# A change to a kernel

A Trainium2 kernel in raw Bass. Each change is traced through the code before it is run; then its result is given, and at the end why.

## The inputs

From the reference program:

~~~python
D_MODEL = 1024
BATCH = 1
SEQ = 256
DEPTH = 1
EPS = 1e-6
GDN_HEADS = 4
GDN_DK = 128
GDN_DV = 128
CONV_K = 4
CHUNK = 64
SWA_HEADS = 8
SWA_DH = 64
DILATED_BRANCHES = ((128, 1), (512, 4), (2048, 16))
SWA_BLOCK = 128
REL_BUCKETS = 32
REL_MAX_DIST = 2048
N_EXPERTS = 32
TOP_K = 4
D_FF = D_MODEL
SWIGLU_LIMIT = 7.0
SWIGLU_ALPHA = 1.702
MOE_BLOCK = 256
IN_WIDTHS = (GDN_HEADS * GDN_DK, GDN_HEADS * GDN_DK, GDN_HEADS * GDN_DV, GDN_HEADS * GDN_DV,
             GDN_HEADS, GDN_HEADS, SWA_HEADS * SWA_DH, SWA_HEADS * SWA_DH, SWA_HEADS * SWA_DH)
IN_DIM = sum(IN_WIDTHS)
CONV_DIM = 2 * GDN_HEADS * GDN_DK + GDN_HEADS * GDN_DV
MIX_WIDTH = GDN_HEADS * GDN_DV + SWA_HEADS * SWA_DH
kernel_name = 'hymba_gdn_dilated_swa_moe'
_drawn_inputs = setup_inputs
def setup_inputs(seed: int = 0) -> dict:
    key = jax.random.key(seed)
    ks = jax.random.split(key, 18)
    f32 = jnp.float32
    L = DEPTH
    nrm = jax.random.normal
    dt = jnp.exp(jax.random.uniform(ks[5], (L, GDN_HEADS), f32, math.log(1e-3), math.log(1e-1)))
    return {
        'x': nrm(ks[0], (BATCH, SEQ, D_MODEL), f32),
        'norm1_w': 1.0 + 0.05 * nrm(ks[1], (L, D_MODEL), f32),
        'w_in': nrm(ks[2], (L, D_MODEL, IN_DIM), f32) * D_MODEL ** -0.5,
        'conv_w': nrm(ks[3], (L, CONV_K, CONV_DIM), f32) * CONV_K ** -0.5,
        'a_log': jnp.log(jax.random.uniform(ks[4], (L, GDN_HEADS), f32, 1.0, 16.0)),
        'dt_bias': dt + jnp.log(-jnp.expm1(-dt)),
        'gdn_norm_w': 1.0 + 0.05 * nrm(ks[6], (L, GDN_DV), f32),
        'q_norm_w': 1.0 + 0.05 * nrm(ks[7], (L, SWA_DH), f32),
        'k_norm_w': 1.0 + 0.05 * nrm(ks[8], (L, SWA_DH), f32),
        'rel_bias': 0.5 * nrm(ks[9], (REL_BUCKETS, SWA_HEADS), f32),
        'w_out': nrm(ks[10], (L, MIX_WIDTH, D_MODEL), f32) * MIX_WIDTH ** -0.5,
        'norm2_w': 1.0 + 0.05 * nrm(ks[11], (L, D_MODEL), f32),
        'w_router': nrm(ks[12], (L, D_MODEL, N_EXPERTS), f32) * D_MODEL ** -0.5,
        'b_router': 0.01 * nrm(ks[13], (L, N_EXPERTS), f32),
        'w_gate_up': nrm(ks[14], (L, N_EXPERTS, D_MODEL, 2 * D_FF), f32) * D_MODEL ** -0.5,
        'b_gate_up': 0.01 * nrm(ks[15], (L, N_EXPERTS, 2 * D_FF), f32),
        'w_down': nrm(ks[16], (L, N_EXPERTS, D_FF, D_MODEL), f32) * D_FF ** -0.5,
        'b_down': 0.01 * nrm(ks[17], (L, N_EXPERTS, D_MODEL), f32),
    }
def setup_inputs(seed=0):
    import zlib
    import numpy as np
    out = dict(_drawn_inputs(seed))
    spreads = {}
    factors = {'k_norm_w': 4.171, 'b_gate_up': 8.0, 'b_down': 8.0}
    for name, (base, spread) in spreads.items():
        noise = np.random.default_rng([zlib.crc32(name.encode()), seed]).standard_normal(out[name].shape)
        drawn = base * np.exp(spread * noise) if base else spread * noise
        out[name] = __import__('jax').numpy.asarray(drawn.astype(out[name].dtype))
    for name, factor in factors.items():
        out[name] = (out[name] * factor).astype(out[name].dtype)
    return out
~~~

## The kernel

This version passes the check below. Parts that the changes do not touch are left out, as marked.

~~~python
import math
from contextlib import ExitStack
import concourse.bass as bass
import numpy as np
from concourse import mybir
ALU = mybir.AluOpType
ACT = mybir.ActivationFunctionType
AX_X = mybir.AxisListType.X
F32 = mybir.dt.float32
I32 = mybir.dt.int32
U32 = mybir.dt.uint32
P = 128
EPS = 1e-6
HG, DK = 4, 128
# ... lines 15 to 19 left out
LIMIT, ALPHA = 7.0, 1.702
FINE_BLOCKS = 10
LATE_BLOCKS, LAST_ORDER = 20, 24
# ... lines 23 to 28 stand in the diff
LOWEST = 3e38
def distance_table(seq):
    dist = seq - 1 - np.arange(seq + P)
# ... lines 32 to 39 left out
    table[bucket, np.arange(seq + P)] = 1.0
    table[REL_BUCKETS] = np.where(held > 0, np.log(np.maximum(held, 1)), MASKED)
    return table
# ... lines 43 to 59 stand in the diff
def stage_counts(stages):
    n, out = 0, {}
    for kind, t, s in ORDER:
        if kind == "gdn":
# ... lines 64 to 66 left out
PE_DONE, DVE_DONE, ACT_DONE = (stage_counts(x) for x in (PE_STAGES, DVE_STAGES, ACT_STAGES))
GDN_SEQ = [(t, s) for kind, t, s in ORDER if kind == "gdn"]
# ... lines 69 to 72 left out
class Tally:
    def __init__(self, eng, sem):
        self.eng, self.sem, self.n = eng, sem, 0
    def mark(self, ins):
        ins.then_inc(self.sem, 1)
        self.n += 1
    def step(self, ins):
        self.mark(ins)
        self.eng.wait_ge(self.sem, self.n)
def hybrid_layer(nc, x, norm1_w, w_in, conv_w, a_log, dt_bias, gdn_norm_w, q_norm_w, k_norm_w,
                 rel_bias, w_out, norm2_w, w_router, b_router, w_gate_up, b_gate_up, w_down,
                 b_down, dist_table, out):
    S, D = x.shape[1], x.shape[2]
    T = S // P
    KT = D // P
    C_GDN = 3 * HG * DK
    C_GATE, C_BA = C_GDN, C_GDN + HG * DK
    C_SWA = C_BA + 2 * HG
    MAXB = N_EXP + (S * TOP_K - N_EXP) // SLOTS + 1
    assert T == 2 and D == 1024 and w_in.shape[2] == C_SWA + 3 * HS * DH
    NB_MAX = MAXB - 1
    TW = S + P
    with ExitStack() as ctx:
        def sb(name, shape, dt=F32):
            return ctx.enter_context(nc.sbuf_tensor(name, shape, dt))
        def sem(name):
            return ctx.enter_context(nc.semaphore(name))
        SLOT = 2048
        ZPAD, ZSWA, MATS = 12 * (S + 4), 3 * T * 512, 6 * 512
        store = sb("store", [P, 4 * SLOT + ZPAD + ZSWA + MATS + 12 * SLOT])
        REST = 4 * SLOT + ZPAD + ZSWA + MATS
        END = REST + 8 * SLOT
        SIDE = END + 2 * SLOT
# ... lines 106 to 117 left out
        gate = store[:, SIDE + SLOT:SIDE + SLOT + D].rearrange("p (t n) -> p t n", t=T)
# ... lines 119 to 121 left out
        ident = sb("ident", [P, P])
# ... lines 123 to 125 left out
        m_in, m_out, m_tri = (gate[:, 1, P * i:P * (i + 1)] for i in range(3))
# ... lines 127 to 130 left out
        gd = sb("gd", [P, 12, T, HG])
        wba = gate[:, 0, S:S + KT * N_EXP].rearrange("p (k n) -> p k n", k=KT)
# ... lines 133 to 146 left out
        hnT = conv[:, 0:HG].rearrange("p c s -> p (c s)").rearrange("p (k n) -> p k n", n=P)
        diag = [sc[:, t, 0:P] for t in range(T)]
        junk = bias[:].rearrange("p h s -> p (h s)").rearrange("p (t d) -> p t d", t=T)
        baT, fold = gate[:, 0, 0:S], nrm[:, 7, 16:16 + 2 * HG]
        mix_gdn, mix_swa = conv[:, HG:2 * HG], conv[:, 2 * HG:3 * HG]
        ug = arena1[:, 0, :].rearrange("p (t n) -> p t n", t=T)
        a1m = arena.rearrange("p (m n) -> p m n", n=512)
        zpm = store[:, 4 * SLOT:4 * SLOT + 6 * 512].rearrange("p (m n) -> p m n", n=512)
        MAT = [dict(N=mats[:, 3 * t + 0], L=mats[:, 3 * t + 1], A=mats[:, 3 * t + 2],
                    D=zpm[:, 3 * t + 0], E=zpm[:, 3 * t + 1], F=zpm[:, 3 * t + 2],
# ... lines 157 to 162 stand in the diff
        bgu = store[:, REST - 512:REST]
        cv = flow[:, 2 * T * D + 2 * SLOT:].rearrange("p (m n) -> p m n", n=512)
# ... lines 165 to 197 left out
        at = [left[t][:, 0:N_EXP] for t in range(T)]
        pos4 = nrm[:, 7, 8:16]
# ... lines 200 to 205 stand in the diff
        ld_win = [sem(f"ld_win{i}") for i in range(4)]
        ld_first = sem("ld_first")
        ld_wout, ld_wr, ld_moe = sem("ld_wout"), sem("ld_wr"), sem("ld_moe")
        ld_tile = [sem(f"ld_tile{i}") for i in range(6)]
# ... lines 210 to 216 stand in the diff
        dist_psum, dist_ready, cw_ready = (sem(n) for n in ("dist_psum", "dist_ready", "cw_ready"))
        z_psum, z_evac, ba_psum = sem("z_psum"), sem("z_evac"), sem("ba_psum")
# ... lines 219 to 222 left out
        swa_sq, swa_ss, swa_root, swa_normed = sem("swa_sq"), sem("swa_ss"), sem("swa_root"), sem("swa_normed")
        qkT_psum = sem("qkT_psum")
# ... lines 225 to 230 stand in the diff
            sem(n) for n in ("h_psum", "h_ready", "h_sq", "h_rstd", "hn_ready", "hT_psum", "hT_left", "hT_right"))
        lg_psum, lg_max, lg_exp, mask_ready, gates_ready, gT_psum, gT_ready = (
# ... lines 233 to 266 left out
        def heads(ap, h=HG):
            return ap.rearrange("p (h n) -> p h n", h=h)
        def wide(cols, n):
            return cols.unsqueeze(2).to_broadcast([cols.shape[0], cols.shape[1], n])
        def each_head(mask):
            return mask.unsqueeze(1).to_broadcast([P, HG, P])
# ... lines 273 to 282 left out
        def tile_dst(tile, odd=0):
            return store[:, bass.ds(slot_at(2 * tile, odd), 2 * SLOT)]
# ... lines 285 to 287 left out
        def half_dst(half, odd):
            return store[:, bass.ds(slot_at(4 * half, odd), 4 * SLOT)]
        side = tile_dst(3, 1)
        @block.sync
        def _(sp):
# ... lines 293 to 297 left out
            sp.wait_ge(consts, 1)
            sp.dma_start(wba[:, :, 0:2 * HG], win[:, :, C_BA:C_BA + 2 * HG]).then_inc(ld_ba, 16)
            sp.dma_start(dtab, dist_table).then_inc(ld_rel, 16)
            sp.dma_start(cw_rows, conv_w[0].rearrange("i (c p) -> (i c) p", p=P)).then_inc(ld_rel, 16)
            for j, c0 in enumerate(PIECES):
                if j == 0:
                    continue
# ... lines 305 to 307 left out
                if j == 3:
                    sp.wait_ge(dist_ready, 1)
                    sp.dma_start(fd_dram, fdist.unsqueeze(1).to_broadcast([HS, P, TW])).then_inc(st_dist, 16)
                if j == 4:
                    sp.wait_ge(st_dist, 16)
# ... lines 313 to 318 stand in the diff
            sp.wait_ge(ld_tile[2], 16)
            sp.dma_start(tile_dst(2, 1), expert_tile(slice(1, 2), 2)).then_inc(ld_tile[2], 16)
            sp.dma_start(extra[:, D:], expert_tile(slice(1, 2), 4)[:, D:]).then_inc(ld_extra, 16)
# ... lines 322 to 337 left out
            sp.wait_ge(gdn_dve, DVE_DONE[1, "N"])
# ... lines 339 to 346 left out
            def expert_of(b):
                return sp.value_load(nbl[0:1, bass.ds(b, 1)], min_val=0, max_val=N_EXP - 1)
            def load_down(m, e, off):
                for hf in range(2):
                    sp.wait_ge(wdn_used, 2 * m + (2 * off + hf - 1))
                    sp.dma_start(tile_dst(4 + hf), expert_tile(bass.ds(e, 1), 4 + hf)).then_inc(ld_tile[4 + hf], 16)
# ... lines 353 to 371 left out
            def load_block(m, e, e_next, down_at, whole, off=0, tiled=None):
                odd = sp.value_load(parity[0:1, bass.ds(m + (off + 1), 1)], min_val=0, max_val=1)
                for half in range(2):
                    if half == down_at:
                        load_down(m, e, off)
                    if whole:
                        sp.wait_ge(wgu_used, 4 * m + (4 * off + 2 * half - 2))
                        sp.wait_ge(ld_tile[2 * half], 16 * m + (16 * off + 16))
                        sp.dma_start(half_dst(half, odd), expert_half(bass.ds(e_next, 1), half)
                                     ).then_inc(ld_tile[2 * half], 16)
                        continue
                    for i in (2 * half, 2 * half + 1):
                        sp.wait_ge(wgu_used, 4 * m + (4 * off + i - 3))
                        sp.wait_ge(ld_tile[i], 16 * tiled if tiled and i % 2 else 16 * m + (16 * off + 16))
                        sp.dma_start(tile_dst(i, odd), expert_tile(bass.ds(e_next, 1), i)).then_inc(ld_tile[i], 16)
                if down_at == 2:
                    load_down(m, e, off)
            sp.wait_ge(consts, 20)
# ... lines 390 to 409 left out
            odd = sp.value_load(parity[0:1, bass.ds(three_less + 1, 1)], min_val=0, max_val=1)
            dst, src = [tile_dst(i, odd) for i in range(2)], [expert_tile(bass.ds(e_last, 1), 4 + i) for i in range(2)]
            sp.wait_ge(wgu_used, 4 * three_less + 6)
            for i, f in enumerate(END_PIECES):
                half, last = f // 4, (END_PIECES + (KT,))[i + 1] - f
                c = slice(f % 4 * D, (f % 4 + last) * D)
                sp.dma_start(dst[half][:, c], src[half][:, c]).then_inc(ld_end[i], 16)
# ... lines 417 to 422 left out
        def _(pool):
            c = Tally(pool, consts)
            c.mark(pool.memset(wba[:], 0.0))
            c.mark(pool.memset(ones[:], 1.0))
            c.mark(pool.memset(ident[:], 0.0))
# ... lines 428 to 432 left out
            c.mark(pool.affine_select(ident[:], ident[:], [[-1, P]], ALU.not_equal, 1.0, base=0,
                                      channel_multiplier=1))
            c.mark(pool.memset(zpad[:, :, 0:CONV_K - 1], 0.0))
            c.mark(pool.affine_select(ucum[:], ones[:], [[1, P]], ALU.is_ge, 0.0, base=0,
                                      channel_multiplier=-1))
            c.mark(pool.affine_select(ustr[:], ones[:], [[1, P]], ALU.is_gt, 0.0, base=0,
                                      channel_multiplier=-1))
            c.mark(pool.iota(iota_p[:], [[1, P]], base=0, channel_multiplier=0,
                             allow_small_or_imprecise_dtypes=True))
            c.mark(pool.iota(iota_b[:], [[1, MAXB]], base=0, channel_multiplier=0,
                             allow_small_or_imprecise_dtypes=True))
            c.mark(pool.iota(col[:, 8:9], [[0, 1]], base=0, channel_multiplier=1,
                             allow_small_or_imprecise_dtypes=True))
            c.mark(pool.iota(parity[:].rearrange("p (h o) -> p h o", o=2), [[0, MAXB // 2], [1, 2]], base=0,
                             channel_multiplier=0))
            c.step(pool.affine_select(m_out[:], m_out[:], [[-1, P]], ALU.is_gt, FAR, base=0,
                                      channel_multiplier=1))
            c.step(pool.affine_select(m_in[:].rearrange("p (b n) -> p b n", n=16),
                                      m_out[:].rearrange("p (b n) -> p b n", n=16),
                                      [[16, P // 16], [0, 16]], ALU.is_ge, FAR, base=15,
                                      channel_multiplier=-1))
            c.mark(pool.affine_select(m_out[:].rearrange("p (b n) -> p b n", n=16),
                                      m_out[:].rearrange("p (b n) -> p b n", n=16),
                                      [[-16, P // 16], [0, 16]], ALU.is_gt, FAR, base=-15,
# ... lines 457 to 462 stand in the diff
                if u < 2:
                    pool.wait_ge(l2_psum, u + 1)
# ... lines 465 to 470 left out
        def _(act):
# ... lines 472 to 474 left out
            act.wait_ge(consts, 1)
            st = Tally(act, act_step)
            act.wait_ge(consts, 8)
# ... lines 478 to 484 left out
            small = [(gd[:, 0, 0], a_log.to_broadcast([P, HG])),
                     (gd[:, 1, 0], dt_bias.to_broadcast([P, HG])),
# ... lines 487 to 491 left out
                     (brt[:], b_router.to_broadcast([P, N_EXP]))]
            act.wait_ge(ld_first, 16)
            for dst, src in small:
                act.dma_start(dst, src).then_inc(ld_small, 16)
            z = Tally(act, z_evac)
            def evac(u):
# ... lines 498 to 501 left out
                elif u <= 6:
                    act.wait_ge(consts, 10)
# ... lines 504 to 507 left out
                else:
                    z.mark(act.copy(gate[:, u - 13], src[:]))
            def flip(u):
                a, t = divmod(u, T)
                act.wait_ge(qkT_psum, u + 1)
                act.wait_ge(dec_dve, 2)
                z.mark(act.activation(qkT[:, a, :, t * P:(t + 1) * P],
                                      heads(bank[z_bank(f"f{u}")][:]), ACT.Copy,
                                      scale=col[:, 17 + a:18 + a]))
# ... lines 517 to 528 left out
            def decays(t):
                act.wait_ge(gap_ready, 2 + t)
                er.mark(act.activation(MAT[t]["N"], MAT[t]["N"], ACT.Exp, scale=-1.0))
                er.mark(act.activation(MAT[t]["L"], MAT[t]["L"], ACT.Exp, scale=-1.0))
                er.mark(act.activation(MAT[t]["A"], MAT[t]["A"], ACT.Exp))
# ... lines 534 to 572 left out
            gdn, pe_, pr = Tally(act, gdn_act), Tally(act, p_exp), Tally(act, pt_ready)
# ... lines 574 to 579 left out
            def h_left(t):
# ... lines 581 to 583 left out
                hl.mark(act.copy(hnT[:, 0:4], heads(bank[TURN_BANK[2 * t]][:])))
# ... lines 585 to 602 left out
            for kind, a, s in ORDER:
                if kind == "z":
                    evac(a)
                elif kind == "s":
                    act.wait_ge(z_evac, evacuated(14))
                    gs.mark(act.activation(gate[:], gate[:], ACT.Silu))
# ... lines 609 to 612 left out
                elif kind == "f":
                    flip(a)
                elif kind == "gdn":
                    m, X = MAT[a], bank[2 * a]
                    if s == "M":
                        act.wait_ge(gdn_dve, DVE_DONE[a, 12])
                        gdn.mark(act.activation(m["E"], m["D"], ACT.Square))
                    elif s == "N":
                        act.wait_ge(gdn_dve, DVE_DONE[a, "M"])
                        gdn.mark(act.activation(nrm[:, 6, 4 * a:4 * a + 4], nrm[:, 5, 4 * a:4 * a + 4],
# ... lines 623 to 629 stand in the diff
                    n = 4 if g < 2 else 2
                    act.wait_ge(s_max, g + 1)
                    for h in range(n):
# ... lines 633 to 644 left out
                elif kind == "G":
# ... lines 646 to 657 left out
            def window(b):
                at8 = act.value_load(win_at[0:1, bass.ds(b, 1)], min_val=0, max_val=KT * S * TOP_K)
                act.wait_ge(wgu_used, 4 * b)
                act.copy(xgT.rearrange("p (i h s) -> p i h s", i=4, h=2),
                         flow[:, bass.ds(at8, KT * SLOTS)].rearrange("p (s h i) -> p i h s", h=2, i=4)
                         ).then_inc(xgT_ready, 1)
            def output(b, src, dst=yb):
                act.wait_ge(wdn_used, 2 * b + 2)
                act.copy(dst, src[:]).then_inc(y_ready, 1)
# ... lines 667 to 715 left out
        def _(dve):
            st = Tally(dve, dve_step)
            Tally(dve, rel_one).mark(dve.memset(rel[REL_BUCKETS:REL_BUCKETS + 1, :], 1.0))
            dve.wait_ge(consts, 9)
            dg = Tally(dve, diag_ready)
            def rstd_diag(t):
                dve.wait_ge(x_sq, t + 1)
                st.step(dve.reciprocal(nrm[:, 1, 2 + t:3 + t], nrm[:, 1, t:t + 1]))
                dg.mark(dve.tensor_scalar(diag[t], ident[:], nrm[:, 1, 2 + t:3 + t], None, ALU.mult))
            xt = Tally(dve, xnT_ready)
            def turned_x(i):
                t, q = divmod(i, 2)
                dve.wait_ge(xT_psum, i + 1)
                xt.mark(dve.tensor_tensor(xnT[:, 4 * q:4 * q + 4, t * P:(t + 1) * P], heads(bank[i][:]),
# ... lines 730 to 736 left out
            dve.wait_ge(consts, 20)
# ... lines 738 to 748 left out
            ba = bank[3][:, 0:T * 2 * HG].rearrange("p (t n) -> p t n", t=T)
            st.mark(dve.tensor_scalar(gd[:, 4], ba[:, :, 0:HG], -1.0, None, ALU.mult))
            dd.mark(dve.tensor_tensor(gd[:, 3], ba[:, :, HG:2 * HG],
                                      gd[:, 1, 0].unsqueeze(1).to_broadcast([P, T, HG]), ALU.add))
            dd.mark(dve.tensor_scalar(col[:, 17:18], col[:, 17:18], DH ** -0.5, None, ALU.mult))
            cr, l2 = Tally(dve, conv_ready), Tally(dve, l2_done)
            def convolve(u):
# ... lines 756 to 759 left out
                for i in range(1, CONV_K):
                    for c in pair:
                        dve.wait_ge(dve_step, st.n - 1)
                        ins = dve.scalar_tensor_tensor(out=conv[:, c, :], in0=zpad[:, c, i:i + S],
                                                       scalar=cw[:, i, c:c + 1], in1=conv[:, c, :],
                                                       op0=ALU.mult, op1=ALU.add)
# ... lines 766 to 771 left out
            st.step(dve.scalar_tensor_tensor(out=gd[:, 3:5], in0=gd[:, 3:5], scalar=0.0, in1=gd[:, 10:12],
                                             op0=ALU.max, op1=ALU.add))
# ... lines 774 to 779 left out
            for t in range(T):
                for h in range(HG):
# ... lines 782 to 791 left out
            for t in range(T):
                dve.wait_ge(gcrow_psum, t + 1)
                for h in range(HG):
                    c, row = slice(h * P, (h + 1) * P), bank[t][:, h * P:(h + 1) * P]
                    dve.scalar_tensor_tensor(out=MAT[t]["N"][:, c], in0=row, scalar=gd[:, 11, t, h:h + 1],
                                             in1=m_in[:], op0=ALU.subtract, op1=ALU.max)
                    dve.scalar_tensor_tensor(out=MAT[t]["L"][:, c], in0=row, scalar=gd[:, 11, t, h:h + 1],
                                             in1=m_out[:], op0=ALU.subtract, op1=ALU.max)
                    last = dve.scalar_tensor_tensor(out=MAT[t]["A"][:, c], in0=row, scalar=gd[:, 5, t, h:h + 1],
# ... lines 801 to 812 left out
            gdn, ss, sn = Tally(dve, gdn_dve), Tally(dve, swa_ss), Tally(dve, swa_normed)
# ... lines 814 to 816 left out
            def h_add(t):
                for hf in range(2):
                    dve.wait_ge(h_psum, 2 * t + hf + 1)
                    v = hx[:, t, hf * 512:(hf + 1) * 512]
                    hr.mark(dve.tensor_tensor(v, bank[H_BANK[2 * t + hf]][:], v, ALU.add))
            def h_right(t):
                dve.wait_ge(hT_psum, 2 * t + 2)
                hrt.mark(dve.tensor_copy(hnT[:, 4:8], heads(bank[TURN_BANK[2 * t + 1]][:])))
            def router(t):
# ... lines 826 to 828 left out
                st.step(dve.scalar_tensor_tensor(out=lg[t][:, 0:N_EXP], in0=bank[4][:, 32 * t:32 * t + N_EXP],
                                                 scalar=nrm[:, 1, 2 + t:3 + t], in1=brt[:],
                                                 op0=ALU.mult, op1=ALU.add))
# ... lines 832 to 837 left out
            def place(t):
                dve.wait_ge(rank_psum, t + 1)
                st.step(dve.scalar_tensor_tensor(out=rm[t], in0=bank[7][:, 32 * t:32 * t + N_EXP], scalar=ABSENT,
                                                 in1=gone[t], op0=ALU.add, op1=ALU.add))
                sr.mark(dve.tensor_tensor(SEL[t].rearrange("p (b s) -> p b s", b=2),
                                          iota_p[:, 0:SLOTS].unsqueeze(1).to_broadcast([P, 2, SLOTS]),
                                          wide(rm[t][:, 0:2], SLOTS), ALU.is_equal))
            def shares(t):
                dve.wait_ge(lg_exp, t + 1)
                st.step(dve.tensor_tensor(share[t], ex[t], mask[t], ALU.mult))
# ... lines 848 to 853 stand in the diff
                    if 8 <= a <= 10:
                        u = a - 8
                        dve.wait_ge(swa_sq, u + 1)
                        ss.mark(dve.reduce_sum(nrm[:, 2, 8 * u:8 * u + 8], heads(sc[:, u % 2], HS), AX_X))
                    continue
                if kind == "n":
                    dve.wait_ge(swa_sq, 4)
                    ss.mark(dve.reduce_sum(nrm[:, 2, 24:32], heads(sc[:, 1], HS), AX_X))
                    dve.wait_ge(swa_root, 1)
                    st.step(dve.reciprocal(nrm[:, 3], nrm[:, 3]))
                    for u in range(2 * T):
                        sn.mark(dve.tensor_tensor(heads(zswa[:, u], HS), heads(zswa[:, u], HS),
# ... lines 866 to 871 stand in the diff
                    continue
                if kind == "H":
                    if a % 2:
                        h_right(a // 2)
                    continue
                if kind == "w":
                    dve.wait_ge(ld_wr, 16)
                    Tally(dve, wr_ready).mark(dve.tensor_tensor(wr, wr, wide(w12[:, KT:2 * KT], N_EXP), ALU.mult))
                    continue
                if kind == "G":
# ... lines 882 to 885 left out
                    continue
                if kind == "M":
                    place(a)
                    continue
                if kind == "gdn":
                    t, m = a, MAT[a]
                    X, Y, Z = bank[2 * t], bank[2 * t + 1], bank[4]
                    if s in PE_STAGES:
                        dve.wait_ge(gdn_psum, PE_DONE[t, s])
                    if s == 1:
                        dve.wait_ge(e_ready, 3 * (t + 1))
                        for k in "NL":
# ... lines 898 to 916 stand in the diff
                        st.step(dve.tensor_tensor(heads(m["I"]), heads(Y[:]), wide(gd[:, 10, t], P), ALU.mult))
                        gdn.mark(dve.tensor_tensor(m["H"], m["H"], m["I"], ALU.subtract))
                    elif s == 8:
                        st.step(dve.tensor_copy(m["F"], Y[:]))
                        gdn.mark(dve.tensor_copy(m["V"], Z[:]))
                    elif s == 9:
                        gdn.mark(dve.tensor_tensor(m["V"], Z[:], m["V"], ALU.add))
                    elif s == 10:
                        if t == 0:
                            st.mark(dve.tensor_tensor(heads(m["I"]), heads(Y[:]), wide(gd[:, 8, t], P), ALU.mult))
                        gdn.mark(dve.tensor_tensor(m["V"], X[:], m["V"], ALU.add))
                    elif s == 11:
                        gdn.mark(dve.tensor_tensor(m["V"], Y[:], m["V"], ALU.add))
                    elif s == 12:
                        if t == 0:
                            st.step(dve.tensor_copy(m["F"], Y[:]))
                            gdn.mark(dve.tensor_copy(m["D"], X[:]))
                        else:
                            st.step(dve.tensor_tensor(heads(m["F"]), heads(Y[:]), wide(gd[:, 7, t], P), ALU.mult))
                            gdn.mark(dve.tensor_tensor(m["D"], X[:], m["F"], ALU.add))
                    elif s == "M":
                        dve.wait_ge(gdn_act, ACT_DONE[t, "M"])
                        gdn.mark(dve.reduce_sum(nrm[:, 5, 4 * t:4 * t + 4], heads(m["E"]), AX_X))
                    elif s == "N":
                        dve.wait_ge(gdn_act, ACT_DONE[t, "N"])
                        dve.wait_ge(gsilu, 1)
                        st.step(dve.reciprocal(nrm[:, 6, 4 * t:4 * t + 4], nrm[:, 6, 4 * t:4 * t + 4]))
                        st.step(dve.tensor_tensor(heads(m["D"]), heads(m["D"]), wide(nrm[:, 6, 4 * t:4 * t + 4], P),
                                                  ALU.mult))
                        gdn.mark(dve.tensor_tensor(m["D"], m["D"], gate[:, t], ALU.mult))
                    elif s == 13:
                        gdn.mark(dve.tensor_scalar(mix_gdn[:, :, t * P:(t + 1) * P], heads(X[:]), col[:, 16:17],
                                                   None, ALU.mult))
                    continue
                g = a
                n = 4 if g < 2 else 2
                if kind == "S":
# ... lines 954 to 957 left out
                    for r in range(2):
# ... lines 959 to 961 left out
                        else:
                            o_ = heads(sc[:, g % 2], 4)[:, r:4:2, :]
                            i_ = swa_s[r][:, 0:S].rearrange("p (h j) -> p h j", h=2)
                            b_ = bias[:, 4 * g + r:4 * g + 4:2, P:2 * P]
                        st.step(dve.tensor_tensor(o_, i_, b_, ALU.add))
                    c0 = 8 * (g % 2)
                    st.step(dve.reduce_max(nrm[:, 4, c0:c0 + n], heads(sc[:, g % 2], n), AX_X))
                    sm.mark(dve.tensor_scalar(nrm[:, 4, c0:c0 + n], nrm[:, 4, c0:c0 + n], -1.0, None, ALU.mult))
                elif kind == "P":
# ... lines 971 to 974 left out
                    v = heads(sc[:, g % 2], n)
# ... lines 976 to 983 left out
            st.step(dve.reduce_sum(oh4[:, 0:N_EXP], ident[:].rearrange("p (c f) -> p f c", c=4), AX_X))
            dve.tensor_copy(oh_cur, oh4[:, 0:1].to_broadcast([P, SLOTS])).then_inc(oh_ready, 1)
# ... lines 986 to 991 left out
            def turned_rows(b, half):
                dve.wait_ge(xgT_psum, half + 1)
                fr[half].mark(dve.tensor_tensor((xgT_second if b else xgT).rearrange("p (i h s) -> p i h s", i=4, h=2)[:, :, half],
                                                heads(bank[FIRST_BANK[half]][:])[:, :, SLOTS * b:SLOTS * (b + 1)],
# ... lines 996 to 1011 left out
            def positions():
# ... lines 1013 to 1016 left out
                st.step(dve.scalar_tensor_tensor(out=jump, in0=bank[6][:, 128:128 + N_EXP], scalar=-float(SLOTS),
                                                 in1=win_of, op0=ALU.add, op1=ALU.subtract))
# ... lines 1019 to 1151 left out
        def _(pe):
            mm, tp = pe.matmul, pe.transpose
            pe.wait_ge(consts, 2)
# ... lines 1155 to 1167 left out
            pe.wait_ge(consts, 20)
# ... lines 1169 to 1186 left out
            def unit(u, ks=range(KT), cs=(0, 1)):
                if ks[0] or cs[0]:
                    dst = bank[z_bank(u)]
                elif u in LATE_UNITS:
                    take_shared(("z", u, None))
                    dst = bank[z_bank(u)]
                else:
                    dst = ring_bank(u)
# ... lines 1195 to 1226 left out
            pe.wait_ge(rel_one, 1)
# ... lines 1228 to 1244 left out
            for t in range(T):
                pe.wait_ge(ug_ready, HG * (t + 1))
# ... lines 1247 to 1262 left out
            gdn = Tally(pe, gdn_psum)
            sp_, pp, op = Tally(pe, s_psum), Tally(pe, pt_psum), Tally(pe, o_psum)
            kT = lambda t, h: conv[:, HG + h, t * P:(t + 1) * P]
            qT = lambda t, h: conv[:, h, t * P:(t + 1) * P]
            vT = lambda t, h: conv[:, 2 * HG + h, t * P:(t + 1) * P]
            hp = Tally(pe, h_psum)
            def project(i, ks):
                t, hf = divmod(i, 2)
                for k in ks:
                    lhsT = mix_gdn[:, k] if k < HG else mix_swa[:, k - HG]
                    last = mm(bank[H_BANK[i]][:], lhsT[:, t * P:(t + 1) * P],
                              wout[:, k, hf * 512:(hf + 1) * 512], start=k == HG, stop=k == HG - 1)
                return last
            def add_residual(t, hf):
                mm(bank[2 * t + hf][:], ident[:], hx[:, t, 512 * hf:512 * (hf + 1)], start=True, stop=False,
# ... lines 1278 to 1285 left out
            def turn(i):
                t, q = divmod(i, 2)
                pe.wait_ge(h_ready, i + 1)
                for k in range(4):
                    c = (4 * q + k) * P
                    ins = tp(bank[TURN_BANK[i]][:, k * P:(k + 1) * P], hx[:, t, c:c + P], ident[:])
# ... lines 1292 to 1316 left out
            for kind, a, s in ORDER:
                if kind in "yz":
# ... lines 1319 to 1325 left out
                    continue
                if kind == "H":
                    turn(a)
                    continue
                if kind == "L":
                    logits(a, 0)
                    logits(a, 1)
                    continue
# ... lines 1334 to 1340 stand in the diff
                    dst = ring_bank(f"f{a}")
                    for c in range(4):
                        ins = tp(dst[:, c * P:(c + 1) * P], zswa[:, a, c * P:(c + 1) * P], ident[:])
                    qt.mark(ins)
                    continue
                if kind == "W":
# ... lines 1347 to 1355 left out
                    ins = project(a, range(HG, KT))
                    if a == 3:
                        Tally(pe, w_used).mark(ins)
                    continue
                if kind == "X":
                    pe.wait_ge(gdn_dve, DVE_DONE[a // 2, 13])
                    hp.mark(project(a, range(HG)))
                    continue
                if kind == "gdn" and s not in PE_STAGES:
                    continue
                if kind == "gdn":
                    t, m = a, MAT[a]
                    X, Y, Z = bank[2 * t], bank[2 * t + 1], bank[4]
# ... lines 1369 to 1374 left out
                    if s == "K":
                        pe.wait_ge(gdn_dve, DVE_DONE[0, 12])
                    take_shared((kind, t, s))
                    def product(dst, lhsT, rhs, start=True, stop=True):
                        for h in range(HG):
                            c = slice(h * P, (h + 1) * P)
                            last = mm(dst[:, c], lhsT(h) if callable(lhsT) else lhsT[:, c],
                                      rhs(h) if callable(rhs) else rhs[:, c], start=start, stop=stop)
                        return last
                    def flip(dst, src):
                        for h in range(HG):
                            c = slice(h * P, (h + 1) * P)
                            last = tp(dst[:, c], src(h) if callable(src) else src[:, c], ident[:])
                        return last
                    kt, qt_, vt = (lambda h, f=f: f(t, h) for f in (kT, qT, vT))
                    if s == 1:
# ... lines 1391 to 1411 stand in the diff
                    elif s == "K":
                        ins = product(Y, kt, MAT[0]["F"])
                    elif s == 8:
                        product(X, m["D"], m["N"])
                        product(Y, m["N"], m["D"])
                        ins = product(Z, m["G"], m["H"])
                    elif s == 9:
                        product(X, m["E"], m["F"])
                        ins = product(Z, m["D"], m["V"])
                    elif s == 10:
                        if t == 0:
                            flip(Y, kt)
                        ins = product(X, m["F"], m["V"])
                    elif s == 11:
                        ins = product(Y, m["N"], m["V"])
                    elif s == 12:
                        product(X, m["A"], m["V"])
                        if t == 0:
                            ins = product(Y, m["I"], m["V"])
                        else:
                            ins = product(Y, qt_, MAT[0]["F"])
                    elif s == 13:
                        ins = flip(X, m["D"])
                    gdn.mark(ins)
                    continue
# ... lines 1437 to 1448 left out
                elif kind == "T":
                    pe.wait_ge(p_ready, g + 1)
                    take_shared((kind, g, None))
                    for c in range(4):
                        ins = tp(bank[7][:, c * P:(c + 1) * P], sc[:, g % 2, c * P:(c + 1) * P], ident[:])
# ... lines 1454 to 1474 left out
            hp.mark(project(3, range(2, HG)))
# ... lines 1476 to 1607 left out
            def down(b, half, last_at=None):
                last = last_at is not None
                dst, turned = (bank[5], actT_last) if last else (bank[7], actT)
# ... lines 1611 to 1735 left out
def kernel(**inputs):
# ... lines 1737 to 1747 left out
    shape = inputs["x"].shape
# ... lines 1749 to 1752 left out
~~~

## The check

Each version is built for the chip and then run in the instruction-level simulator with its race detector on. The run must end, and the outputs must be finite and agree with the reference within bounds. A version can fail by a data race, a semaphore race, a deadlock, NaN or inf, wrong values, a read of memory that it has not written, or a refusal by the build. The simulator fills memory that was never written with NaN and refuses most reads of bytes that still belong to an earlier tile.

## Change 1, to the kernel above

~~~diff
--- before.py
+++ after.py
@@ -23,6 +23,8 @@
 END_PIECES = (0, 2, 4, 6, 7)
 TABLE_BLOCK = 12
 SLOTS = 64
+FINE = 16
+BLOCKS = 64
 MASKED = -1e30
 FAR = 1e30
 ABSENT = 1024.0
@@ -43,17 +45,17 @@
 RING = [1, 0, *range(2, 12), "f0", "f1", "f2", "f3"]
 LATE_UNITS = {12: 4, 13: 7, 14: 4}
 def attention_order():
-    text = ("z7 01 11 y8 02 z8 y9 12 z9 y10 13 03 14 z10 04 y11 05 n0 z11 06 f0 f1 15 f2 f3 y12 S0 z12 07 P0 S1 "
-            "y13 z13 P1 08 T0 16 S2 09 O0 P2 17 T1 0A S3 O1 P3 0B y14 T2 0C 0M z14 1K s0 O2 S4 18 T3 P4 W0 O3 0N "
+    text = ("z7 01 11 y8 02 z8 y9 12 z9 y10 J0 z10 0E 1E n0 07 y11 17 z11 f0 f1 08 f2 f3 y12 S0 z12 09 P0 S1 "
+            "y13 0A z13 P1 T0 0B S2 O0 P2 T1 0C S3 y14 O1 P3 1K T2 0M z14 s0 O2 S4 18 T3 P4 W0 O3 0N "
             "19 T4 0D 1A S5 O4 1B W1 P5 T5 X0 1C O5 1M X1 w0 1N W2 A0 H0 H1 1D R0 L0 W3 G0 M0 X2")
-    names = {str(i): i for i in range(10)} | {"A": 10, "B": 11, "C": 12, "D": 13, "K": "K", "M": "M", "N": "N"}
+    names = {str(i): i for i in range(10)} | {"A": 10, "B": 11, "C": 12, "D": 13} | {c: c for c in "EKMN"}
     return [("gdn", int(w[0]), names[w[1]]) if w[0] in "01" else (w[0], int(w[1:]), None)
             for w in text.split()]
 ORDER = attention_order()
-PE_STAGES = {1, 2, 3, 4, 5, 6, 7, "K", 8, 9, 10, 11, 12, 13}
-DVE_STAGES = PE_STAGES | {"M", "N"}
-ACT_STAGES = {3, 4, 5, 7, 8, 9, "M", "N"}
-BANK4_STAGES = {2, 4, 5, 8, 9}
+PE_STAGES = {1, 2, 7, "K", 8, 9, 10, 11, 12, 13}
+DVE_STAGES = PE_STAGES | {"E", "M", "N"}
+ACT_STAGES = {7, 8, 9, "M", "N"}
+BANK4_STAGES = {2, 8, 9}
 BANK4 = [step for step in ORDER if (step[0] == "gdn" and step[2] in BANK4_STAGES)
          or (step[0] == "z" and LATE_UNITS.get(step[1]) == 4)]
 BANK7 = [step for step in ORDER if step[0] in "TO" or (step[0] == "z" and LATE_UNITS.get(step[1]) == 7)]
@@ -157,6 +159,11 @@
                     G=a1m[:, 2 * t], H=a1m[:, 2 * t + 1], I=zswa[:, t], V=zswa[:, 2 + t])
                for t in range(T)]
         cw_rows = mats[0:CONV_K * 12, 5, 0:P]
+        n_cols = MAT[0]["E"][:, 0:P].rearrange("p (g j) -> p g j", j=FINE)
+        n_sq, t_sq = (MAT[0]["F"][0:BLOCKS, FINE * FINE * i:FINE * FINE * (i + 1)] for i in range(2))
+        t_new = MAT[1]["E"][0:BLOCKS, 0:FINE * FINE]
+        t_cols = MAT[1]["F"][:, 0:P].rearrange("p (g i) -> p g i", i=FINE)
+        same_block = gate[:, 1, 3 * P:4 * P]
         fdist = pt[0:HS, 0, 0:TW]
         dtab = pt[0:REL_BUCKETS + 1, 1, 0:TW]
         wout = store[:, REST + 4 * SLOT:REST + 8 * SLOT].rearrange("p (k n) -> p k n", n=D)
@@ -200,6 +207,8 @@
         bank = [ctx.enter_context(nc.psum_tensor(f"bank{i}", [P, 512], F32)) for i in range(8)]
         swa_s = [bank[5], bank[6]]
         fd_dram = nc.dram_tensor("bias_by_distance", [HS, P, TW], F32, kind="Internal").ap()
+        n_dram = nc.dram_tensor("fine_blocks", [T * HG, P * FINE], F32, kind="Internal").ap()
+        t_dram = nc.dram_tensor("fine_inverses", [T * HG, P * FINE], F32, kind="Internal").ap()
         ld_x = [sem(f"ld_x{t}") for t in range(T)]
         ld_nrows, ld_w2p, ld_ba, ld_small, ld_rel = (
             sem(n) for n in ("ld_nrows", "ld_w2p", "ld_ba", "ld_small", "ld_rel"))
@@ -210,7 +219,7 @@
         ld_extra, ld_side = sem("ld_extra"), sem("ld_side")
         ld_end = [sem(f"ld_end{i}") for i in range(len(END_PIECES))]
         st_dist, ld_bias, st_out = sem("st_dist"), sem("ld_bias"), sem("st_out")
-        consts, rel_one = sem("consts"), sem("rel_one")
+        consts, rel_one, block_mask = sem("consts"), sem("rel_one"), sem("block_mask")
         dve_step, act_step, pool_step = sem("dve_step"), sem("act_step"), sem("pool_step")
         w12_psum, w12_ready, wr_ready = sem("w12_psum"), sem("w12_ready"), sem("wr_ready")
         x_sq, diag_ready, xT_psum, xnT_ready = sem("x_sq"), sem("diag_ready"), sem("xT_psum"), sem("xnT_ready")
@@ -225,6 +234,8 @@
         conv_ready, silu_ready, gsilu = sem("conv_ready"), sem("silu_ready"), sem("gsilu")
         l2_sq, l2_psum, l2_root, l2_done = sem("l2_sq"), sem("l2_psum"), sem("l2_root"), sem("l2_done")
         gdn_psum, gdn_dve, gdn_act = sem("gdn_psum"), sem("gdn_dve"), sem("gdn_act")
+        n_ready, st_n, ld_n, t_ready, st_t, ld_t = (
+            sem(n) for n in ("n_ready", "st_n", "ld_n", "t_ready", "st_t", "ld_t"))
         s_psum, s_max, p_exp, p_ready, pt_psum, pt_ready, o_psum, o_ready = (
             sem(n) for n in ("s_psum", "s_max", "p_exp", "p_ready", "pt_psum", "pt_ready", "o_psum", "o_ready"))
         h_psum, h_ready, h_sq, h_rstd, hn_ready, hT_psum, hT_left, hT_right = (
@@ -313,6 +324,18 @@
                     sp.dma_start(bias[:], bass.AP(fd_dram.tensor, S - 1 - P, [[TW - 1, P], [P * TW, HS], [1, S]])
                                  ).then_inc(ld_bias, 16)
                     sp.dma_start(wout, w_out[0].rearrange("(k p) n -> p k n", p=P)).then_inc(ld_wout, 16)
+            def by_column(dram):
+                return bass.AP(dram.tensor, 0, [[FINE, P], [P * FINE, T * HG], [1, FINE]])
+            def by_block(dram):
+                return bass.AP(dram.tensor, 0, [[FINE * FINE, BLOCKS], [1, FINE * FINE]])
+            sp.wait_ge(n_ready, T)
+            sp.dma_start(by_column(n_dram), n_cols).then_inc(st_n, 16)
+            sp.wait_ge(st_n, 16)
+            sp.dma_start(n_sq, by_block(n_dram)).then_inc(ld_n, 16)
+            sp.wait_ge(t_ready, 1)
+            sp.dma_start(by_block(t_dram), t_sq).then_inc(st_t, 16)
+            sp.wait_ge(st_t, 16)
+            sp.dma_start(t_cols, by_column(t_dram)).then_inc(ld_t, 16)
             for i in (3, 0, 1, 2):
                 sp.wait_ge(z_psum, 2 * (3 if i == 3 else 4 + i) + 3)
                 sp.dma_start(tile_dst(i), expert_tile(slice(0, 1), i)).then_inc(ld_tile[i], 16)
@@ -457,6 +480,13 @@
                                       channel_multiplier=1))
             c.mark(pool.affine_select(m_tri[:], m_tri[:], [[1, P]], ALU.is_ge, -FAR, base=0,
                                       channel_multiplier=-1))
+            sb_ = Tally(pool, block_mask)
+            blocks = same_block.rearrange("p (b n) -> p b n", n=FINE)
+            sb_.step(pool.memset(same_block, 1.0))
+            sb_.step(pool.affine_select(blocks, blocks, [[FINE, P // FINE], [0, FINE]], ALU.is_ge, 0.0,
+                                        base=FINE - 1, channel_multiplier=-1))
+            sb_.mark(pool.affine_select(blocks, blocks, [[-FINE, P // FINE], [0, FINE]], ALU.is_ge, 0.0, base=0,
+                                        channel_multiplier=1))
             sq = Tally(pool, swa_sq)
             for u in range(2 * T):
                 pool.wait_ge(z_evac, evacuated(u + 7))
@@ -623,7 +653,7 @@
                                                 ACT.Sqrt, bias=col[:, 0:1], scale=1.0 / DK))
                     elif s in ACT_STAGES:
                         act.wait_ge(gdn_psum, PE_DONE[a, s])
-                        dst = {3: "E", 4: "N", 5: "E", 7: "N", 8: "E", 9: "N"}[s]
+                        dst = {7: "N", 8: "E", 9: "N"}[s]
                         gdn.mark(act.copy(m[dst], X[:]))
                 elif kind == "S":
                     g = a
@@ -848,6 +878,22 @@
                 st.step(dve.reduce_sum(nrm[:, 7, 2 + t:3 + t], share[t], AX_X))
                 st.step(dve.reciprocal(nrm[:, 7, 4 + t:5 + t], nrm[:, 7, 2 + t:3 + t]))
                 st.step(dve.tensor_scalar(gates[t], share[t], nrm[:, 7, 4 + t:5 + t], None, ALU.mult))
+            nr = Tally(dve, n_ready)
+            n_of, t_of, new_of = (m.rearrange("q (a b) -> q a b", b=FINE) for m in (n_sq, t_sq, t_new))
+            def invert_blocks():
+                dve.wait_ge(ld_n, 16)
+                st.step(dve.tensor_copy(t_of, n_of.rearrange("q i c -> q c i")))
+                st.step(dve.memset(t_sq[:, 0:FINE * FINE:FINE + 1], 1.0))
+                for j in range(1, FINE - 1):
+                    shape = [BLOCKS, j, FINE - 1 - j]
+                    part = new_of[:, 0:j, j + 1:FINE]
+                    st.step(dve.tensor_tensor(part, n_of[:, j + 1:FINE, j].unsqueeze(1).to_broadcast(shape),
+                                              t_of[:, 0:j, j].unsqueeze(2).to_broadcast(shape), ALU.mult))
+                    ins = dve.tensor_tensor(t_of[:, 0:j, j + 1:FINE], t_of[:, 0:j, j + 1:FINE], part, ALU.add)
+                    if j < FINE - 2:
+                        st.step(ins)
+                    else:
+                        Tally(dve, t_ready).mark(ins)
             n_exp = 0
             for kind, a, s in ORDER:
                 if kind == "z":
@@ -866,6 +912,9 @@
                                                   wide(nrm[:, 3, 8 * u:8 * u + 8], DH), ALU.mult))
                     continue
                 if kind in "syfWXLTR":
+                    continue
+                if kind == "J":
+                    invert_blocks()
                     continue
                 if kind == "A":
                     h_add(a)
@@ -898,19 +947,19 @@
                             st.mark(dve.scalar_tensor_tensor(out=m[k], in0=X[:], scalar=-1.0, in1=m[k],
                                                              op0=ALU.mult, op1=ALU.mult))
                         gdn.mark(dve.tensor_tensor(m["A"], Y[:], m["A"], ALU.mult))
+                        dve.wait_ge(dve_step, st.n - 1)
+                        nr.mark(dve.reduce_sum(n_cols[:, HG * t:HG * (t + 1), :],
+                                               m["N"].rearrange("p (h b j) -> p h j b", h=HG, j=FINE), AX_X))
                     elif s == 2:
-                        st.step(dve.tensor_copy(m["D"], X[:]))
-                        st.step(dve.tensor_tensor(heads(m["G"]), heads(m["D"]), each_head(ident[:]), ALU.add))
                         gdn.mark(dve.tensor_tensor(heads(m["H"]), heads(Z[:]), wide(gd[:, 2, t], P), ALU.mult))
-                    elif s == 3:
-                        gdn.mark(dve.tensor_copy(m["F"], Y[:]))
-                    elif s == 4:
-                        st.step(dve.tensor_copy(m["D"], Y[:]))
-                        gdn.mark(dve.tensor_tensor(m["G"], Z[:], m["G"], ALU.add))
-                    elif s == 5:
-                        gdn.mark(dve.tensor_tensor(m["G"], Z[:], m["G"], ALU.add))
-                    elif s == 6:
-                        gdn.mark(dve.tensor_tensor(m["G"], X[:], m["G"], ALU.add))
+                    elif s == "E":
+                        dve.wait_ge(ld_t, 16)
+                        dve.wait_ge(block_mask, 3)
+                        gdn.mark(dve.tensor_tensor(
+                            m["G"].rearrange("p (h b i) -> p h b i", h=HG, i=FINE),
+                            t_cols[:, HG * t:HG * (t + 1), :].unsqueeze(2).to_broadcast([P, HG, P // FINE, FINE]),
+                            same_block.rearrange("p (b i) -> p b i", i=FINE).unsqueeze(1).to_broadcast(
+                                [P, HG, P // FINE, FINE]), ALU.mult))
                     elif s == 7:
                         gdn.mark(dve.tensor_copy(m["D"], Y[:]))
                     elif s == "K":
@@ -1334,7 +1383,7 @@
                 if kind == "M":
                     ranks(a)
                     continue
-                if kind in "snwARGP":
+                if kind in "snwARGPJ":
                     continue
                 if kind == "f":
                     pe.wait_ge(swa_normed, a + 1)
@@ -1391,21 +1440,8 @@
                         product(X, kt, kt)
                         ins = product(Y, kt, qt_)
                     elif s == 2:
-                        flip(X, m["N"])
                         pe.wait_ge(silu_ready, 6)
                         ins = flip(Z, vt)
-                    elif s == 3:
-                        product(X, m["D"], m["N"])
-                        ins = product(Y, m["N"], m["D"])
-                    elif s == 4:
-                        product(X, m["F"], m["E"])
-                        product(Y, m["E"], m["F"])
-                        ins = product(Z, m["E"], m["G"])
-                    elif s == 5:
-                        product(X, m["D"], m["N"])
-                        ins = product(Z, m["N"], m["G"])
-                    elif s == 6:
-                        ins = product(X, m["E"], m["G"])
                     elif s == 7:
                         product(X, m["G"], m["L"])
                         ins = product(Y, m["L"], m["G"])
~~~

### Trace

1. Hunks in the diff's order.
 - Constants `FINE = 16`, `BLOCKS = 64`.
 - `attention_order`: stages 3 to 6 go, "J" and "E" arrive, and 07, 08, 09, 0A, 0B, 0C, 17 and 1K move earlier. The stage sets and `BANK4_STAGES` shrink.
 - New views: `n_cols` in MAT[0] E, `n_sq` and `t_sq` in MAT[0] F, `t_new` in MAT[1] E, `t_cols` in MAT[1] F, `same_block` in gate tile 1, columns 384:512.
 - Two Internal DRAM tensors, [8, 2048] each.
 - New semaphores block_mask, n_ready, st_n, ld_n, t_ready, st_t, ld_t.
 - SP: four DMAs in a chain, ahead of the expert tiles.
 - Pool: three mask instructions.
 - ACT: copies for stages 3, 4, 5 removed.
 - DVE: `invert_blocks`, a reduction in stage 1, stage "E", stages 3 to 6 removed.
 - PE: skips "J", stages 3 to 6 and the flip of N removed.

2. Are the DRAM layouts consistent? `by_column` puts partition p, group g, j at 16p + 2048g + j. `by_block` reads block q at 256q. For g=1, p=17, j=3 the address is 2048 + 272 + 3 = 2323, which is block 9, row 1, column 3. There are 8 heads-by-tiles times 8 blocks, so 64 blocks. The largest address is 16*127 + 2048*7 + 15 = 16383, inside 16384. Both patterns agree and stay in bounds, and the SBUF side takes its partitions from dim 0.

3. Is the reduction legal and right? `m["N"].rearrange("p (h b j) -> p h j b")` is [128, 4, 16, 8], reduced over b into [128, 4, 16]. The `m_in` mask keeps one 16-column block per row, so the sum picks that block. Before it, N, L and A are marked. N's mark is older than L's, and `dve.wait_ge(dve_step, st.n - 1)` covers all dve_step marks but L's. N has completed.

4. Does the inversion compute the right thing? `t_of` starts as N transposed with a unit diagonal (offsets 0, 17, ..., 255: 16 elements).
 - j=1: part is [64, 1, 14], adding N[i,1]*T[1,0] to T[i,0].
 - j=7: part is [64, 7, 8].
 - j=14: part is [64, 14, 1], and the last add marks `t_ready`.
 - j=0 has no earlier column to update, so starting at 1 is sound.
 This is forward substitution for the inverse, stored as (c, i). The removed code seeded G with the transposed N plus identity, which is the same orientation. Every dependent operation is stepped.

5. Does the SP chain deadlock? `sp.wait_ge(n_ready, T)` needs DVE 01 and 11. The earlier piece loop's slot waits are left out. From the later tile waits `2 * (...) + 3` (9, 11, 13, 15), the last users of the four slots are pieces 3, 4, 5, 6. Loading piece 6 would then need a z_psum count around 7, which comes before unit 10. DVE at J waits `ld_n`, at 0E waits `ld_t`. PE meets its first dependence on E at 07, after z10. No cycle is seen in the printed lines.

6. Are the borrowed buffers free? `n_cols` is read by the store, then `st_n` is waited on. ACT next writes E[0] at stage 8, behind PE 08, which depends on 0E and so on `ld_t`. `t_sq` is stored before `st_t` is waited on, and F[0] is rewritten at DVE 08, after `ld_t`. `t_cols` is read by 1E on DVE and rewritten by DVE at 18. `t_new` belongs to DVE until 18. D, E and F lie over `zpad`, whose convolution readers on DVE precede stage 1. The visible lines give no conflict here.

7. Is `same_block` intact when read? Pool writes gate[:,1,384:512], and m_in, m_out and m_tri end at 384. DVE waits `block_mask` 3, where Pool steps two and marks the third. ACT overwrites gate[:,1] for unit 14, which PE issues after 0C, far behind 1E. It is intact.

8. The reordering needs its own check, since the matrices also borrow from `zswa`: `I=zswa[:, t], V=zswa[:, 2 + t]`. So V[0] is zswa[:,2] and V[1] is zswa[:,3]. The readers as attention data are the f steps: `ins = tp(dst[:, c * P:(c + 1) * P], zswa[:, a, c * P:(c + 1) * P], ident[:])`. Step f2 reads zswa[:,2], all 512 columns. I[0] is zswa[:,0], first written at 0A, after f0 on PE and ordered through PE's stage 10 mark.
 What about V[0]? Its first writer is DVE stage 8: `gdn.mark(dve.tensor_copy(m["V"], Z[:]))`. The old text had "f0 f1 15 f2 f3 ... 08", so PE had done f2 before it marked 08. The new text has "f0 f1 08 f2 f3", and 08 now precedes f2.

9. Follow both queues there.
 - PE: 08 products into X, Y, Z, `gdn.mark(ins)`, then f2: wait `swa_normed` 3, take a ring bank, four transposes of zswa[:,2].
 - DVE: `dve.wait_ge(gdn_psum, PE_DONE[0, 8])`, `st.step(dve.tensor_copy(m["F"], Y[:]))`, then the copy into V[0] = zswa[:,2].
 Does anything make that copy wait for f2? The f2 completion is signalled on `qkT_psum`, by `qt.mark(ins)`. The DVE branch for s == 8 is printed whole and waits on nothing but gdn_psum and its own dve_step. DVE skips "f" (`if kind in "syfWXLTR": continue`). The gdn_psum count at 08 is reached before f2 is issued, so it carries no order with f2.
 Does PE order f2 before DVE's write, or after it? `pe.wait_ge(swa_normed, a + 1)` refers to the normalisation at n0, before 07. The body of `ring_bank` is left out; the printed `evac` and `flip` release banks through `z_evac` on ACT, and nothing visible there orders f2 with DVE 08. Even a wait in it could only put f2 after the V write, which would then transpose Z's values in place of keys. Neither order comes from a semaphore that preserves the k tile.

10. Is the overlap real in memory? V[0] spans 512 fp32 on all 128 partitions, and f2's four transposes cover the same 512 columns. The write is a DVE SBUF write and the read a PE SBUF read, separate queues. The Trainium skill's architecture overview says engines run in parallel and synchronise only through semaphores. V[1] at 18 comes after f3, so only tile 2 is hit.

11. Remaining moves: 1K reads MAT[0] F after `DVE_DONE[0, 12]`. 0M's Square into E[0] comes after DVE 12. DVE_DONE is rebuilt from ORDER and includes "E". The multiply of stage E has 4-D operands [128, 4, 8, 16] with unit partition step, and nothing shown makes that illegal.

12. Weighing: the new inversion path holds in layout, arithmetic and waits. The moved stage 08 lets DVE overwrite zswa[:,2] while PE's f2 has yet to read it, with no wait between. This is present on every schedule as an unordered pair, and the race detector should report it before any wrong key values reach the output comparison. The forecast is a data race between DVE's V[0] write and PE's f2 transposes.

Verdict before the run: it fails with a data race (chance of passing: 4 in 100).

### Result

The version failed with a data race.

~~~text
RaceCondition: Single-core race (core 0)
WRITE(store) without proper synchronization with prior op READ(store) which is PE instruction #242, but this WRITE is only synchronized with PE instructions through #241.
Prior Instruction I-3074 :  PE Matmult wait:S[z_evac]>=12 out=[dt.float32@bank7_set:[[512, 128], [1, 128]]] in=[dt.float32@ident_set:[[128, 128], [1, 128]], dt.float32@store_set+12336:[[42032, 128], [1, 128]]] start_tensor_calc=True stop_tensor_calc=True is_transpose=True tile_size=(128, 128) tile_position=(0, 0) 
Current Instruction I-1935 : DVE TensorCopy wait:S[dve_step]>=85 out=[dt.float32@store_set+12336:[[42032, 128], [1, 512]]] in=[dt.float32@bank4_set:[[512, 128], [1, 512]]]  update:S[gdn_dve]++1
~~~

## Why change 1 failed

Another version passed the same check. Against the failing version:

~~~diff
--- before.py
+++ after.py
@@ -45,7 +45,7 @@
 RING = [1, 0, *range(2, 12), "f0", "f1", "f2", "f3"]
 LATE_UNITS = {12: 4, 13: 7, 14: 4}
 def attention_order():
-    text = ("z7 01 11 y8 02 z8 y9 12 z9 y10 J0 z10 0E 1E n0 07 y11 17 z11 f0 f1 08 f2 f3 y12 S0 z12 09 P0 S1 "
+    text = ("z7 01 11 y8 02 z8 y9 12 z9 y10 J0 z10 0E 1E n0 07 y11 17 z11 f0 f1 f2 f3 08 y12 S0 z12 09 P0 S1 "
             "y13 0A z13 P1 T0 0B S2 O0 P2 T1 0C S3 y14 O1 P3 1K T2 0M z14 s0 O2 S4 18 T3 P4 W0 O3 0N "
             "19 T4 0D 1A S5 O4 1B W1 P5 T5 X0 1C O5 1M X1 w0 1N W2 A0 H0 H1 1D R0 L0 W3 G0 M0 X2")
     names = {str(i): i for i in range(10)} | {"A": 10, "B": 11, "C": 12, "D": 13} | {c: c for c in "EKMN"}
~~~

In the failing text `f0 f1 08 f2 f3`, PE marks `gdn_psum` for stage 08 and then runs f2, whose transposes read `zswa[:, a, ...]` with a = 2. On DVE, stage 8 waits only for `PE_DONE[t, s]` and its own `dve_step`, then runs `gdn.mark(dve.tensor_copy(m["V"], Z[:]))`, and `V=zswa[:, 2 + t]` makes V[0] the same bytes.

The offset agrees: 8192 + 3120 + 1024 = 12336, the address in both I-3074 (PE, 128 columns) and I-1935 (DVE, 512 columns, from bank4). DVE's wait covers PE through #241, and the reader is #242. f2 signals only `qt.mark(ins)`, which this DVE branch never awaits.

The repair puts 08 behind f3. PE's mark for 08 then follows every f2 read, because the Trainium skill's TensorE page says matmuls complete in program order, and DVE already waits for that mark. That cures the fault. The same order protected the kernel before the change.

A chip could be harmed too: nothing holds V[0]'s write until f2 has read the tile, so f2 may transpose stage 8 data in place of attention input (not run). The rule comes from the skill's overview: engines synchronise only through semaphores.

The trace in hindsight. The forecast was right, by the real cause. Steps 8 and 9 decided it, and the message confirms buffer, engines and direction.

Step 9 overstates once: the count "is reached before f2 is issued". The mark fires when 08's last product completes, and f2 may already be queued; it is held by `z_evac` >= 12 in the message. The conclusion, no order with f2, stands.

Recounted and sound: 2323 as block 9, row 1, column 3; top address 16383; parts [64, 1, 14], [64, 7, 8], [64, 14, 1]; waits 9, 11, 13, 15.

Step 5 guessed the piece-loop waits ("around 7") and step 9 left `ring_bank` open; both rest on left-out lines. The passing version settles in the simulator the doubts on deadlock, borrowed E and F, `same_block` and the 4-D multiply, since it keeps them all.

To carry over. When a change reorders a shared schedule list, check for each moved stage which aliased buffers it writes on another engine, and whether the semaphore mark it waits for still follows the last read of those bytes.
